# A change to a kernel

A Trainium2 kernel in raw Bass. Each change is traced through the code before it is run; then its result is given, and at the end why.

## The inputs

From the reference program:

~~~python
D_MODEL = 1024
BATCH = 1
SEQ = 512
DEPTH = 2
GRID_W = 64
CTX_LEN = 256
D_MIX = D_MODEL
BRANCH_W = D_MIX // 2
A_HEADS = 8
A_QK = BRANCH_W // (2 * A_HEADS)
A_V = 2 * A_QK
CONV_W = 3
C_HEADS = 8
C_HEAD_DIM = BRANCH_W // C_HEADS
NA_KH = 8
NA_KW = 16
D_GROUPS = 8
D_GROUP_W = BRANCH_W // D_GROUPS
Q_BLOCK = 128
ROPE_BASE = 10000.0
EPS = 1e-6
N_EVEN = (DEPTH + 1) // 2
N_ODD = DEPTH // 2
EVEN_IN = 8 * BRANCH_W
ODD_IN = 6 * BRANCH_W
DEPTH_2 = 1
SSD_HEADS = 8
SSD_HEAD_DIM = 64
SSD_D = SSD_HEADS * SSD_HEAD_DIM
SSD_GROUPS = 2
SSD_STATE = 128
SSD_CONV = 4
SSD_CHUNK = 128
SSD_CONV_DIM = SSD_D + 2 * SSD_GROUPS * SSD_STATE
SSD_COLS = SSD_D + SSD_CONV_DIM + SSD_HEADS
RWKV_HEADS = 8
RWKV_HEAD_DIM = 64
RWKV_D = RWKV_HEADS * RWKV_HEAD_DIM
DECAY_LORA = 64
AAA_LORA = 64
GATE_LORA = 128
RWKV_COLS = 3 * RWKV_D + DECAY_LORA + AAA_LORA + GATE_LORA
RWKV_GN_EPS = 64e-5
D_MIX_2 = SSD_D + RWKV_D
D_IN = SSD_COLS + RWKV_COLS
D_FF = 2816
FFN_CONV = 3
NORM_EPS = 1e-6
def setup_inputs(seed=0):
    out = dict(first_inputs(seed))
    for name, value in second_inputs(seed + 1).items():
        if name != "x":
            out[name + "_2"] = value
    return out
def setup_inputs(seed=0):
    import zlib
    import numpy as np
    out = dict(_drawn_inputs(seed))
    spreads = {}
    factors = {'lam_a': 8.0,
     'rpb_c': 6.343,
     'ssd_conv_b_2': 3.525,
     'ssd_d_2': 3.027,
     'rwkv_w2_2': 8.0,
     'rwkv_a0_2': 4.118,
     'rwkv_k_k_2': 3.667,
     'rwkv_k_a_2': 2.803,
     'rwkv_ln_w_2': 3.634,
     'rwkv_ln_b_2': 8.0,
     'ffn_conv_b_2': 3.793}
    for name, (base, spread) in spreads.items():
        noise = np.random.default_rng([zlib.crc32(name.encode()), seed]).standard_normal(out[name].shape)
        drawn = base * np.exp(spread * noise) if base else spread * noise
        out[name] = __import__('jax').numpy.asarray(drawn.astype(out[name].dtype))
    for name, factor in factors.items():
        out[name] = (out[name] * factor).astype(out[name].dtype)
    return out
~~~

## The kernel

This version passes the check below. Parts that the changes do not touch are left out, as marked.

~~~python
import math
from contextlib import ExitStack
import concourse.bass as bass
import numpy as np
from concourse import mybir
F32 = mybir.dt.float32
F32R = mybir.dt.float32r
ALU = mybir.AluOpType
ACT = mybir.ActivationFunctionType
AX = mybir.AxisListType
P = 128
D = 1024
KD = D // P
S = 512
L = 256
TX = S // P
# ... lines 17 to 20 left out
FT = BW // P
EPS = 1e-6
BANK = 512
# ... lines 24 to 37 left out
RWKV_GN_EPS = 64e-5
# ... lines 39 to 41 left out
    def __init__(self, eng, sem, base=0):
        self.eng, self.sem, self.base, self.n = eng, sem, base, 0
# ... lines 44 to 47 left out
    def link(self, instruction):
        self.inc(instruction)
        self.eng.wait_ge(self.sem, self.base + self.n)
# ... lines 51 to 54 left out
        self.tok = self.at(f"{name}_token_parts", [P, 2, KD, tokens], F32R, self.tok_at)
# ... lines 56 to 58 left out
    def semaphore(self, name):
        handle = self.nc.alloc_semaphore(name)
        self.stage_semaphores.append(handle)
        return handle
# ... lines 63 to 70 left out
def bank(env, b, width=BANK, at=0):
    return env.PS[:, b * BANK + at : b * BANK + at + width]
CW = 256
PASSES = ((0, 0), (0, 1), (1, 0))
class Region:
    def __init__(self, env, prefix, offset):
        self.env, self.prefix, self.offset = env, prefix, offset
# ... lines 78 to 82 left out
    def __init__(self, env, name, source, chunks, parts, ahead=False):
        self.env, self.nc, self.source, self.chunks, self.parts = env, env.nc, source, chunks, parts
        self.hi_done, self.lo_done = env.semaphore(name + "_weights_hi"), env.semaphore(name + "_weights_lo")
# ... lines 86 to 110 left out
    def hi(self, act, i, s, freed=None):
        act.wait_ge(self.env.raw_in[s], self.base[s] + 16 + 16 * i)
        if freed is not None:
            act.wait_ge(*freed)
        self.nc.scalar.copy(self.slot(2 * i + s, s)[:, 0], self.env.raw[s][:]).then_inc(self.hi_done, 1)
    def lo(self, pool, c, s):
        pool.wait_ge(self.hi_done, c + 1)
        parts = self.slot(c, s)
        self.nc.gpsimd.tensor_tensor(parts[:, 1], self.env.raw[s][:], parts[:, 0].bitcast(F32), ALU.subtract).then_inc(
            self.lo_done, 1)
# ... lines 121 to 126 left out
    def transposed(self, s, f, out, tokens, cols=P):
        env = self.env
# ... lines 129 to 137 left out
        env = self.env
        for n, (wp, tp) in enumerate(PASSES):
# ... lines 140 to 148 left out
    wide = [env.at(f"{name}_half{i}", [P, 2, KD, BANK], F32R, offset) for i, offset in enumerate(offsets)]
# ... lines 150 to 155 left out
    done = {unit: n + 1 for n, unit in enumerate(half_tiles)}
    lead_chunks, lead_tokens = lead
    sem = lambda n: env.semaphore(f"{name}_{n}")
    mix_hi, mix_lo, product, squared, based, root_ready, gated, added = (
        sem("mix_hi"), sem("mix_lo"), sem("product"), sem("squared"), sem("based"), sem("root"), sem("gated"), sem("added"))
    resquared, reroot, inverse, scaled, turned, affine_done, hi_done, lo_done, step = (
        sem("resquared"), sem("reroot"), sem("inverse"), sem("scaled"), sem("turned"), sem("affine"), sem("hi_done"), sem("lo_done"),
        sem("step"))
    ss = junk[:, D + 2 * P : D + 2 * P + 4 * tiles].rearrange("p (t x) -> p t x", x=4)
    y, diag = junk[:, 0:D], [junk[:, D + j * P : D + (j + 1) * P] for j in range(2)]
    out = lambda i, h=0, n=2: env.PS[:, (2 * (i % 2) + h) * BANK : (2 * (i % 2) + h + n) * BANK]
    back = lambda i: env.PS[:, (4 + 2 * (i % 2)) * BANK : (6 + 2 * (i % 2)) * BANK].rearrange("p (k t) -> p k t", t=P)
    cols = lambda i: slice(jobs[i][2] * P, (jobs[i][2] + 1) * P)
    part = lambda p, i: env.tok[:, p, :, cols(i)]
# ... lines 170 to 172 left out
        def _(sp):
            for s in range(2):
                sp.wait_ge(ring.lo_done, ring.chunks - 1 + s)
                sp.dma_start(env.raw[s][:], next_ring.source[s]).then_inc(env.raw_in[s], 16)
        @block.gpsimd
        def _(pool):
            for c in range(2, ring.chunks):
                ring.lo(pool, c, c % 2)
            for s in range(2):
                next_ring.lo(pool, s, s)
# ... lines 183 to 187 left out
            def square(i, h):
                if done[i, h] > 1:
                    act.wait_ge(squared, done[i, h] - 1)
                act.wait_ge(product, done[i, h])
                nc.scalar.activation(
                    y[:, h * BANK : (h + 1) * BANK], out(i, h, 1), ACT.Square, scale=D**-0.5, accum_out=ss[:, i, h : h + 1]).then_inc(squared, 1)
            def root(i):
                act.wait_ge(squared, done[i, 1])
                act.wait_ge(based, i + 1)
                nc.scalar.activation(ss[:, i, 1:2], ss[:, i, 1:2], ACT.Sqrt, bias=ss[:, i, 0:1]).then_inc(root_ready, 1)
# ... lines 198 to 207 left out
            def hi(i):
                act.wait_ge(affine_done, i + 1)
                nc.scalar.copy(part(0, i), back(i)).then_inc(hi_done, 1)
# ... lines 211 to 249 left out
            def turn(i):
                x, t = jobs[i][0:2]
                pe.wait_ge(scaled, i + 1)
                if i >= 2:
                    pe.wait_ge(lo_done, i - 1)
                for k in range(KD):
                    m = nc.tensor.matmul(back(i)[:, k, :], x[:, t, k * P : (k + 1) * P], diag[i % 2], start=True, stop=True)
                m.then_inc(turned, 1)
# ... lines 258 to 292 left out
            def invert(i):
                q = ss[:, i, 2:3]
                dve.wait_ge(reroot, i + 1)
                nc.vector.reciprocal(q, q).then_inc(inverse, 1)
            def affine(i):
                gain, shift = jobs[i][4:]
                dve.wait_ge(turned, i + 1)
                m = nc.vector.tensor_tensor(back(i), back(i), wide_column(gain), ALU.mult)
                if shift is not None:
                    st.link(m)
                    m = nc.vector.tensor_tensor(back(i), back(i), wide_column(shift), ALU.add)
                m.then_inc(affine_done, 1)
            def lo(i):
                dve.wait_ge(affine_done, i + 1)
                dve.wait_ge(hi_done, i + 1)
                nc.vector.tensor_tensor(part(1, i), back(i), part(0, i).bitcast(F32), ALU.subtract).then_inc(lo_done, 1)
# ... lines 309 to 342 left out
        rows = mod_row[:, (first + 2 * i) * MW : (first + 2 * i + 2) * MW].rearrange("p (c x) -> p c x", x=MW)
# ... lines 344 to 353 left out
        sem = lambda n: env.semaphore("front_" + n)
        sb = lambda n, shape: ctx.enter_context(nc.sbuf_tensor("front_" + n, shape, F32))
        cond, npre = sb("cond", [P, KD, 32]), sb("npre", [P, 2, KD, 2])
        lam, lam_t, lam_s, ss = sb("lam", [P, 4, A_QK]), sb("lam_t", [P, A_QK]), sb("lam_s", [P, 2]), sb("ss", [P, NT])
# ... lines 358 to 368 left out
        tables_in, swap_ready, rope_done, based, conv_step = sem("tables_in"), sem("swap"), sem("rope_done"), sem("based"), sem("conv_step")
# ... lines 370 to 374 left out
        mod_ready, mod_added, cols_ready, affine = sem("mod_ready"), sem("mod_added"), sem("cols_ready"), sem("affine")
        lam_dot, lam_exp, step = sem("lam_dot"), sem("lam_exp"), sem("step")
        squares, mean_ready, root_ready, scaled, turned, raw_even, raw_odd = (
            sem("squares"), sem("mean"), sem("root"), sem("scaled"), sem("turned"), sem("raw_even"), sem("raw_odd"))
        normed, hi_done, lo_pool, lo_dve = sem("normed"), sem("hi_done"), sem("lo_pool"), sem("lo_dve")
# ... lines 380 to 428 left out
                def lo(j):
                    pool.wait_ge(hi_done, j + 1)
                    pool.wait_ge(normed, j + 1)
                    nc.gpsimd.tensor_tensor(job_part(j, 1), job_norm(j), job_part(j, 0).bitcast(F32), ALU.subtract).then_inc(lo_pool, 1)
# ... lines 433 to 620 left out
                def lo(j):
                    dve.wait_ge(hi_done, j + 1)
                    dve.wait_ge(normed, j + 1)
                    nc.vector.tensor_tensor(job_part(j, 1), job_norm(j), job_part(j, 0).bitcast(F32), ALU.subtract).then_inc(lo_dve, 1)
# ... lines 625 to 692 left out
def load_even_head(eng, head, parts, stack, arrived, which=(0, 1)):
    r = head % (P // A_QK)
    rows = slice(r * A_QK, (r + 1) * A_QK)
    for part in which:
# ... lines 697 to 705 left out
        sem = lambda name: env.semaphore("da_" + name)
        sb = lambda name, shape: ctx.enter_context(nc.sbuf_tensor("da_" + name, shape, F32))
        neg_max, sums, recip, ratio = sb("neg_max", [P, 2]), sb("sums", [P, 2, 2]), sb("recip", [P, 8, 2]), sb("ratio", [P, 1])
# ... lines 709 to 713 left out
        max_ready, exp_done, combined, turned = [sem(f"max{m}") for m in range(2)], [sem(f"exp{m}") for m in range(2)], sem("combined"), sem("turned")
# ... lines 715 to 750 left out
                def turn(u):
                    _, _, _, kts = unit(u)
                    pe.wait_ge(combined, u + 3)
                    pe.wait_ge(turned_out, u + 1)
                    for j in range(len(kts)):
                        r = nc.tensor.transpose(env.PS[:, T0 + j * P : T0 + (j + 1) * P], at[u % 2][:, j * P : (j + 1) * P], env.ident[:])
                    r.then_inc(turned, 1)
# ... lines 758 to 796 left out
                def out(u):
                    hh, qt, _, _ = unit(u)
                    act.wait_ge(pv_ready, u + 3)
                    nc.scalar.activation(
                        O[:, qt, hh * A_V : (hh + 1) * A_V],
                        env.PS[:, O0 + (u % 2) * BANK : O0 + (u % 2) * BANK + A_V],
                        ACT.Copy, scale=recip[:, u % 8, 0:1]).then_inc(o_out, 1)
# ... lines 804 to 830 left out
                def weight(u):
                    dve.wait_ge(dve_step, st.base + st.n)
                    st.inc(nc.vector.scalar_tensor_tensor(
                        ratio[:], recip[:, u % 8, 1:2], env.neg_lam[:], sums[:, u % 2, 0:1], ALU.mult, ALU.mult))
# ... lines 835 to 854 left out
    G = NT * A_HEADS
    with ExitStack() as ctx:
        sem = lambda name: env.semaphore("dp_" + name)
        sb = lambda name, shape: ctx.enter_context(nc.sbuf_tensor("dp_" + name, shape, F32))
        ss = sb("ss", [P, G])
        sq = pT[:, E_K * FT : (E_K + 1) * FT].rearrange("p f t -> p (f t)")
        heads = O[:].rearrange("p t (h d) -> p (t h) d", d=A_V)
        step, mean_ready, root_ready, normed, turned, mixed = (
            sem("step"), sem("mean"), sem("root"), sem("normed"), sem("turned"), sem("mixed"))
        with nc.Block() as block:
            @block.sync
            def _(sp):
                ring.load_rest(sp)
            @block.gpsimd
            def _(pool):
                ring.lo(pool, 0, 0)
                pool.wait_ge(normed, 1)
                ring.lo(pool, 1, 1)
# ... lines 873 to 889 left out
            def _(act):
                for s in range(2):
                    ring.hi(act, 0, s)
                act.wait_ge(mean_ready, 1)
                nc.scalar.activation(ss[:], ss[:], ACT.Sqrt).then_inc(root_ready, 1)
            @block.tensor
            def _(pe):
                pe.wait_ge(normed, 1)
                for f in range(FT):
                    for n, tiles in enumerate((range(TX), range(TX, NT))):
                        for j, t in enumerate(tiles):
                            m = nc.tensor.transpose(bank(env, (2 * f + n) % 8, P, j * P), O[:, t, f * P : (f + 1) * P], env.ident[:])
                        m.then_inc(turned, 1)
# ... lines 903 to 908 left out
        pT, vN = sb(layer, "pT", [P, 5 * FT, ST]), sb(layer, "v", [P, NT, BW])
        flat = pT[:].rearrange("p n t -> p (n t)")
        ring = Ring(env, "even", A["w_in_even"], sum(EVEN_CHUNKS) + 2, env.operands("even", ST), ahead=True)
# ... lines 912 to 927 left out
        mix = [pT[:, g * FT : (g + 1) * FT, :] for g in (E_Q, E_Z)]
        env.ring = Ring(env, "odd", A["w_in_odd"], sum(ODD_CHUNKS) + 4, env.chunk_parts("odd"), ahead=True)
        norm = lambda r: (env.gain[:, 1, :, r], env.shift[:, 1, :, r])
# ... lines 931 to 939 left out
        sem = lambda name: env.semaphore("odd_" + name)
# ... lines 941 to 947 left out
            def _(sp):
                ring.load_rest(sp)
                sp.wait_ge(n_ready, 2 * NT + TX)
                for tensor, source in tables:
                    sp.dma_start(tensor, source).then_inc(tables_in, 16)
                sp.wait_ge(tables_in, 16 * len(tables))
            @block.gpsimd
            def _(pool):
                ring.all_lo(pool, 1)
# ... lines 957 to 1009 left out
    rows = slice(r % 2 * C_HD, (r % 2 + 1) * C_HD)
# ... lines 1011 to 1014 left out
    rows = slice(r % 2 * C_HD, (r % 2 + 1) * C_HD)
# ... lines 1016 to 1022 left out
        sem = lambda name: env.semaphore("ff_" + name)
        token_ready, token_out, feat_ready, mixed, gated, scaled = (
            sem("token"), sem("token_out"), sem("feature"), sem("mixed"), sem("gated"), sem("scaled"))
        hi_done, lo_done = sem("hi_done"), sem("lo_done")
# ... lines 1027 to 1052 left out
            def _(pool):
                for s in range(2):
                    ring.lo(pool, s, s)
# ... lines 1056 to 1087 left out
def stage_neighbourhood(env, pT, kT, vN, parts, stacks, bias, scored, ring):
# ... lines 1089 to 1092 left out
    with ExitStack() as ctx:
        sem = lambda name: env.semaphore("na_" + name)
        sb = lambda name, shape: ctx.enter_context(nc.sbuf_tensor("na_" + name, shape, F32))
# ... lines 1096 to 1098 left out
        top, neg_max, sums, recip = sb("top", [P, 2, 2]), sb("neg_max", [P, 2]), sb("sums", [P, 4, 2]), sb("recip", [P, 16])
        more_bias_in, more_stacked = sem("more_bias_in"), [sem(f"more_stacked{h}") for h in range(2)]
        scores_ready, max_ready, exp_done, turned, turned_out = sem("scores"), sem("max"), sem("exp"), sem("turned"), sem("turned_out")
        pv_ready, o_out, dve_step, inverted, spread = sem("pv"), sem("o_out"), sem("step"), sem("inverted"), sem("spread")
# ... lines 1103 to 1106 left out
        cols = lambda t: slice(t * P, (t + 1) * P)
# ... lines 1108 to 1123 left out
            def _(pool):
                for handle in old:
                    pool.sem_clear(handle)
# ... lines 1127 to 1143 left out
                def turn(u):
                    pe.wait_ge(exp_done, u + 1)
                    if u:
                        pe.wait_ge(turned_out, u)
                    for j in range(NT):
                        r = nc.tensor.transpose(env.PS[:, T0 + j * P : T0 + (j + 1) * P], ex[u % 2][:, cols(j)], env.ident[:])
                    r.then_inc(turned, 1)
# ... lines 1151 to 1221 left out
                def out(n):
                    at = O0 + n % 2 * BANK
                    view = pT[:, O_GN * FT + n // TX, cols(n % TX)]
                    dve.wait_ge(pv_ready, n + 1)
                    dve.wait_ge(spread, n + 1)
                    st.link(nc.vector.tensor_tensor(view, env.PS[:, at + P : at + 2 * P], view, ALU.mult))
                    nc.vector.tensor_tensor(view, env.PS[:, at : at + P], view, ALU.mult).then_inc(o_out, 1)
# ... lines 1229 to 1247 left out
def layer_odd(env):
    nc, A = env.nc, env.A
    with ExitStack() as layer:
        sb = lambda name, shape: layer.enter_context(nc.sbuf_tensor("odd_" + name, shape, F32))
        pT = sb("pT", [P, 3 * FT, S])
# ... lines 1253 to 1283 left out
T_XS, T_B, T_C, T_R, T_K, T_V, T_LO, T_GL = 0, 4, 6, 8, 12, 16, 20, 21
RW_TILES = 14
# ... lines 1286 to 1288 left out
TH = TX * SSD_HEADS
HD = 64
MASKED = 1e30
def stage_second(env, ring, pT, mix, pT_at, rest_at, early, dt_consts, loads):
# ... lines 1293 to 1295 left out
    with ExitStack() as ctx:
        sem = lambda name: env.semaphore("sec_" + name)
        sb = lambda name, shape, dtype=F32: ctx.enter_context(nc.sbuf_tensor("sec_" + name, shape, dtype))
# ... lines 1299 to 1329 left out
        with nc.Block() as block:
# ... lines 1331 to 1424 left out
                def turn(t):
                    pe.wait_ge(normed, t + 1)
                    for f in range(FT):
                        m = nc.tensor.transpose(bank(env, 3, P, f * P), y[:, t % 2, f * P : (f + 1) * P], env.ident[:])
                    m.then_inc(turned, 1)
# ... lines 1430 to 1467 left out
            def _(act):
# ... lines 1469 to 1486 left out
                def norm(t):
# ... lines 1488 to 1490 left out
                    for g in range(2):
                        nc.scalar.activation(
                            junk[:, g * 2 * P : (g + 1) * 2 * P], y[:, t % 2, g * 2 * P : (g + 1) * 2 * P], ACT.Square,
                            accum_out=ss[:, t, g : g + 1]).then_inc(squared, 1)
# ... lines 1495 to 1550 left out
            def _(dve):
                st = Steps(dve, step)
                def convolve(f):
                    dve.wait_ge(based, f + 1)
                    for i in range(3):
                        back = 3 - i
# ... lines 1557 to 1605 left out
                def invert(t):
                    dve.wait_ge(root_ready, t + 1)
                    nc.vector.reciprocal(ss[:, t, :], ss[:, t, :]).then_inc(inverse, 1)
                def mixed(t):
# ... lines 1610 to 1655 left out
CHUNKS = S // RW_CHUNK
G_RB, G_N, G_X, G_AK, G_RK, G_B, G_K, G_A, G_V = range(9)
def head_sums(env, out, src, f):
    nc, C2 = env.nc, env.C2
    for j in range(TX):
        m = nc.tensor.matmul(
            out[32 * j : 32 * (j + 1), :], C2["head"][:, f, :], src[:, j * P : (j + 1) * P], start=f == 0, stop=f == FT - 1)
    return m
def head_spread(env, first_bank, values, f):
    nc, C2 = env.nc, env.C2
    for j in range(TX):
        rows = slice(32 * j, 32 * (j + 1))
        m = nc.tensor.matmul(bank(env, first_bank + j, P, f * P), C2["spread"][rows, f, :], values[rows, :], start=True, stop=True)
    return m
def spread_view(env, first_bank, f):
    banks = env.PS[:, first_bank * BANK : (first_bank + TX) * BANK].rearrange("p (j x) -> p j x", x=BANK)
    return banks[:, :, f * P : (f + 1) * P]
def by_tile(v):
    return v.rearrange("p (j x) -> p j x", x=P)
def stage_rwkv_features(env, pT, W, G, quarter):
    nc, C2 = env.nc, env.C2
    with ExitStack() as ctx:
# ... lines 1678 to 1682 left out
        norm = ctx.enter_context(nc.sbuf_tensor("rwf_norm", [P, P], F32))
# ... lines 1684 to 1686 left out
        u_ready, sig_done, a_done, scaled, g_ready, g_out, sq_done = (
            sem("u"), sem("sig"), sem("a_sig"), sem("scaled"), sem("g"), sem("g_out"), sem("sq"))
        sums_ready, norm_out, inverse_ready, spread_ready, kk_ready = sem("sums"), sem("norm_out"), sem("inverse"), sem("spread"), sem("kk")
        cum_ready, exp_done, step, less_ready = sem("cum"), sem("exp"), sem("step"), sem("less")
        a_ready, b_ready, k_ready, rk_ready, ended = sem("a"), sem("b"), sem("k"), sem("rk"), sem("ended")
        turned, turned_out, bonus_ready = sem("turned"), sem("turned_out"), sem("bonus")
        naturals = [(G_V, v), (G_A, k), (G_B, ended_b), (G_K, ended_k)]
        flat = lambda x: x.rearrange("p f t -> p (f t)")
        chunks = lambda x: x.rearrange("p f (c j) -> p (f c) j", j=RW_CHUNK)
        ends = lambda: W["end"][:].rearrange("p f c -> p (f c)").unsqueeze(2).to_broadcast([P, FT * CHUNKS, RW_CHUNK])
        with nc.Block() as block:
# ... lines 1698 to 1775 left out
            def _(dve):
# ... lines 1777 to 1792 left out
                dve.wait_ge(scaled, FT)
# ... lines 1794 to 1804 left out
                nc.vector.tensor_scalar(chunks(k)[:, :, 0:1], chunks(kkn)[:, :, 0:1], -1.0, None, ALU.mult).then_inc(a_ready, 1)
                dve.wait_ge(step, st.n)
                dve.wait_ge(b_ready, 1)
                nc.vector.tensor_tensor(chunks(ended_b), chunks(bT), ends(), ALU.mult).then_inc(ended, 1)
                nc.vector.tensor_tensor(kT, kT, inv, ALU.mult).then_inc(k_ready, 1)
                dve.wait_ge(k_ready, 1)
                nc.vector.tensor_tensor(chunks(ended_k), chunks(kT), ends(), ALU.mult).then_inc(ended, 1)
# ... lines 1812 to 1814 left out
                dve.wait_ge(turned, TX)
                for f in range(FT):
                    st.inc(nc.vector.tensor_tensor(v[:, f, :], bank(env, f), v[:, f, :], ALU.mult))
# ... lines 1818 to 1824 stand in the diff
        sem = lambda name: env.semaphore("rwc_" + name)
        product, masked = sem("product"), sem("masked")
        first, t1_out, second, x_out, flipped, xt_out, xt_done = ([sem(f"{n}{b}") for b in range(2)] for n in (
            "first", "t1_out", "second", "x_out", "flipped", "xt_out", "xt_done"))
# ... lines 1829 to 1834 stand in the diff
        t1, xt = (lambda b: flat(2 * b)), (lambda b: flat(FT + 2 * b))
        turned = lambda b: xt(b).rearrange("p (a c l) -> p a c l", c=2, l=HD)
        cuts = lambda b: t1(b).rearrange("p (c a l) -> p c a l", c=2, l=HD)
        tiles = lambda v: v.rearrange("p (g l) -> p g l", l=HD)
        pairs = lambda v: v.rearrange("p (a h l) -> p a h l", h=2, l=HD)
        home = lambda n, b: G[:, n, 2 * b : 2 * b + 2, :].rearrange("p t c -> p (t c)")
        eye = lambda n: C2["eye"][:].unsqueeze(1).to_broadcast([P, n, HD])
# ... lines 1842 to 1849 left out
        def done(copy, b, h):
            for c in range(2):
                got = two_banks(4 * b + 2)[half(h)].rearrange("p (a c l) -> p a c l", c=2, l=HD)
                copy(pairs(xt(b))[half(c), :, h, :], got[:, :, c, :]).then_inc(xt_done[b], 1)
        with nc.Block() as block:
            @block.tensor
            def _(pe):
                for p in range(PAIRS):
# ... lines 1858 to 1860 left out
                    for f in (2 * q, 2 * q + 1):
                        out = lambda c, h, at, n: env.PS[half(c), (4 * (p % 2) + 2 * (f % 2) + h) * BANK + at : (4 * (p % 2) + 2 * (f % 2) + h) * BANK + at + n]
                        tok = lambda c: slice(t * P + c * HD, t * P + (c + 1) * HD)
# ... lines 1864 to 1959 left out
                for c in range(1, CHUNKS):
                    tok = slice(c * RW_CHUNK, (c + 1) * RW_CHUNK)
# ... lines 1962 to 1973 left out
                    for f in range(FT):
                        for h in range(2):
                            at = (2 + 2 * (t % 2) + h) * BANK + c % 2 * 256 + f * HD
                            m = nc.tensor.matmul(env.PS[half(h), at : at + HD], state[half(h), f, :], pT[half(h), T_R + f, tok], start=True, stop=True)
# ... lines 1978 to 1980 left out
            def _(pool):
                ends = W["end"][:].rearrange("p f c -> p (f c)").unsqueeze(2).to_broadcast([P, FT * CHUNKS, HD])
                diagonal = pT[:, T_K : T_K + FT, :].rearrange("p f (c l) -> p (f c) l", l=HD)
# ... lines 1984 to 1989 stand in the diff
            def _(act):
                for lv in range(LEVELS - 1):
                    for b in range(2):
                        act.wait_ge(flipped[b], lv + 1)
                        nc.scalar.copy(xt(b), two_banks(4 * b + 2)).then_inc(xt_out[b], 1)
# ... lines 1995 to 1997 left out
                def solved(t):
                    act.wait_ge(w_ready, t + 1)
                    for m in range(2):
                        nc.scalar.copy(w_parts[m][:, t, :].rearrange("p (f h l) -> p f h l", h=2, l=HD), by_pair(0, m)).then_inc(w_out, 1)
                def valued(t):
                    act.wait_ge(n_ready, t + 1)
                    nc.scalar.copy(tokens(0, t), by_chunk(6, 0)).then_inc(n_out, 1)
                    out = y[:, :, t * P : (t + 1) * P].rearrange("p f (c l) -> p f c l", l=HD)
                    nc.scalar.copy(out, by_chunk(6, 1)).then_inc(n_out, 1)
                solved(0)
                for t in range(TX):
                    if t + 1 < TX:
                        solved(t + 1)
# ... lines 2011 to 2018 stand in the diff
                ring.prefetch(sp)
                ring.load_rest(sp)
            @block.vector
            def _(dve):
                for p in range(PAIRS):
                    t, q = p // 2, p % 2
                    dve.wait_ge(product, p + 1)
                    out = G[:, G_RB : G_RK + 1, t, q * 256 : (q + 1) * 256].rearrange("p m (b l) -> p m b l", l=HD)
                    got = env.PS[:, 4 * (p % 2) * BANK : (4 * (p % 2) + 4) * BANK].rearrange("p (b x) -> p b x", x=BANK)[:, :, 0 : 5 * HD]
                    nc.vector.tensor_tensor(
                        out, got.rearrange("p b (m l) -> p m b l", l=HD), C2["masks"][:].unsqueeze(2).to_broadcast([P, 5, 4, HD]), ALU.mult).then_inc(masked, 1)
# ... lines 2030 to 2033 left out
                for lv in range(1, LEVELS):
                    for b in range(2):
                        dve.wait_ge(first[b], lv)
                        nc.vector.tensor_tensor(
                            tiles(t1(b)), tiles(two_banks(4 * b)), C2["level"][:, lv, :].unsqueeze(1).to_broadcast([P, 16, HD]), ALU.mult).then_inc(t1_out[b], 1)
# ... lines 2039 to 2064 left out
                for c in range(1, CHUNKS):
                    if c < CHUNKS - 1:
                        dve.wait_ge(state_ready, c)
                        for h in range(2):
                            new = pT[half(h), 0:FT, c * HD : (c + 1) * HD]
                            got = env.PS[half(h), h * BANK : h * BANK + 256].rearrange("p (f l) -> p f l", l=HD)
                            nc.vector.tensor_tensor(states[(c + 1) % 2][half(h)], got, new, ALU.add).then_inc(state_out, 1)
# ... lines 2072 to 2129 stand in the diff
def stage_ffn_up(env, ring, down_ring, fT, yb, taps, conv_b):
    nc, A = env.nc, env.A
    with ExitStack() as ctx:
        sem = lambda name: env.semaphore("ffu_" + name)
        ready, based, conv_done, gated, product_done, hi_done, lo_done, step = (
            sem("ready"), sem("based"), sem("conv"), sem("gated"), sem("product"), sem("f_hi"), sem("f_lo"), sem("step"))
# ... lines 2136 to 2138 left out
        with nc.Block() as block:
            @block.sync
            def _(sp):
                ring.load_rest(sp)
                ring.prefetch_next(sp, down_ring)
            @block.gpsimd
            def _(pool):
                ring.all_lo(pool, 1)
                for s in range(2):
                    down_ring.lo(pool, s, s)
            @block.tensor
            def _(pe):
                for s in range(2):
                    pe.wait_ge(ring.lo_done, s + 1)
# ... lines 2153 to 2216 left out
def down_tile(env, ring, fT, c, t, by_half=False):
    order = [(r, n, h) for r in range(2) for n in range(3) for h in range(2)]
    for r, n, h in sorted(order, key=lambda x: x[2]) if by_half else order:
        wp, tp = PASSES[n]
# ... lines 2221 to 2227 left out
def stage_ffn_down(env, ring, fT, gate, Y, store):
    nc, A = env.nc, env.A
    with ExitStack() as ctx:
        sem = lambda name: env.semaphore("ffd_" + name)
        ss = ctx.enter_context(nc.sbuf_tensor("ffd_ss", [P, TX, 2], F32))
        multiplied, half_ready, squared, mean_ready, root_ready, updated, half_updated, step = (
# ... lines 2234 to 2237 left out
        cols = lambda h: slice(h * BANK, (h + 1) * BANK)
        with nc.Block() as block:
# ... lines 2240 to 2249 left out
            def _(pool):
                ring.all_lo(pool, 1)
# ... lines 2252 to 2268 left out
            def _(act):
# ... lines 2270 to 2273 left out
                def root(t):
                    act.wait_ge(mean_ready, t + 1)
                    r = ss[:, t, 1:2] if t == LAST else ss[:, t, 0:1]
                    nc.scalar.activation(r, r, ACT.Sqrt, bias=ss[:, t, 0:1] if t == LAST else 0.0).then_inc(root_ready, 1)
# ... lines 2278 to 2318 left out
def layer_second(env):
    nc, A = env.nc, env.A
    with ExitStack() as block2:
        top = nc.sbuf_base
        with ExitStack() as mixers:
            sb = lambda name, shape: mixers.enter_context(nc.sbuf_tensor("mix_" + name, shape, F32))
            post_mix = sb("post_mix", [P, D])
            mix_at = nc.sbuf_base
            mix = sb("mix", [P, KD, S])
# ... lines 2328 to 2338 left out
            stage_second(env, env.ring, pT, mix, pT_at, mix_at + 4 * FT * S, const(EARLY), const(DT), loads)
            region = Region(env, "rw", env.tok_at)
            G, g = region("chunks", [P, 9, TX, BW]), region("g", [P, FT, S])
            quarter = [w[:].rearrange("p k n -> p (k n)").rearrange("p (f t) -> p f t", t=S) for w in env.raw]
            quarter += [G[:, j].rearrange("p t c -> p (t c)").rearrange("p (f t) -> p f t", t=S) for j in range(2)]
            W = {"g": g, "end": sb("end", [P, FT, CHUNKS])}
            stage_rwkv_features(env, pT, W, G, quarter)
# ... lines 2346 to 2359 stand in the diff
        down_ring = Ring(env, "ffd", down, FF_T // 2, env.chunk_parts("ffd"), ahead=True)
        stage_ffn_up(env, env.ring, down_ring, fT, yb, taps, conv_b)
        stage_ffn_down(env, down_ring, fT, post_ffn[:], yb[:].rearrange("p b h t -> p b (h t)"), env.store)
def build_program(nc, A, out):
# ... lines 2364 to 2366 left out
    with ExitStack() as ctx:
        sb = lambda name, shape: ctx.enter_context(nc.sbuf_tensor(name, shape, F32))
        env.PS = ctx.enter_context(nc.psum_tensor("banks", [P, 8 * BANK], F32))
# ... lines 2370 to 2379 left out
        env.raw_in = [ctx.enter_context(nc.semaphore(f"weight_chunk_in{s}")) for s in range(2)]
        env.raw_count = [0, 0]
        env.even_stacked = [ctx.enter_context(nc.semaphore(f"even_stacked{s}")) for s in range(2)]
        env.bias_in = ctx.enter_context(nc.semaphore("na_bias_in"))
# ... lines 2384 to 2402 left out
            def _(sp):
                sp.wait_ge(stored, 16 * (TX + 1))
def chunked(w, width=CW):
    K, N = w.shape
    return np.ascontiguousarray(w.reshape(K // P, P, N // width, width).transpose(2, 1, 0, 3))
# ... lines 2408 to 2421 left out
def dft_constants():
# ... lines 2423 to 2426 left out
    scale = 1.0 / np.sqrt(S * C_HD)
# ... lines 2428 to 2454 left out
def second_arrays(I):
# ... lines 2456 to 2465 left out
    for name, key in (("w0", "rwkv_w0"), ("a0", "rwkv_a0"), ("k_k", "rwkv_k_k"), ("k_a", "rwkv_k_a"), ("ssd_norm", "ssd_norm")):
        a["c2_" + name] = columns(I[key + "_2"][0])
    a["c2_lora"] = np.concatenate([I["rwkv_w2_2"][0], I["rwkv_a2_2"][0]])
    a["c2_g2"] = I["rwkv_g2_2"][0]
    same = np.arange(P)[:, None] // HD == np.arange(P) // HD
    a["c2_r_k"] = np.where(same[:, None], I["rwkv_r_k_2"][0].reshape(FT, P).T[:, :, None], np.float32(0))
# ... lines 2472 to 2478 stand in the diff
    a["ffn_up"] = chunked(up)
    a["ffn_taps"] = I["ffn_conv_w_2"][0].reshape(3, 2, FF_T, P).transpose(3, 1, 2, 0)
    a["ffn_conv_b"] = I["ffn_conv_b_2"][0].reshape(2, FF_T, P).transpose(2, 0, 1)
    a["ffn_down"] = I["ffn_w_down_2"][0].reshape(FF_T // 2, 2, P, D).transpose(0, 2, 1, 3)
    return a
def host_arrays(I):
# ... lines 2485 to 2511 left out
def kernel(**inputs):
# ... lines 2513 to 2517 left out
    A = {k[3:]: nc.dram_tensor(k, v.shape, mybir.dt.from_np(v.dtype), kind="ExternalInput").ap() for k, v in arrays.items()}
# ... lines 2519 to 2522 left out
~~~

## The check

Each version is built for the chip and then run in the instruction-level simulator with its race detector on. The run must end, and the outputs must be finite and agree with the reference within bounds. A version can fail by a data race, a semaphore race, a deadlock, NaN or inf, wrong values, a read of memory that it has not written, or a refusal by the build. The simulator fills memory that was never written with NaN and refuses most reads of bytes that still belong to an earlier tile.

## Change 1, to the kernel above

~~~diff
--- before.py
+++ after.py
@@ -1818,7 +1818,173 @@
 TILES4 = ((0, 0), (0, 1), (1, 0), (1, 1))
 DIAGONAL = ((0, 0), (1, 1), (1, 0), (0, 1))
 half = lambda c: slice(c * HD, (c + 1) * HD)
-def stage_rwkv_core(env, pT, W, G, y, ring):
+LATER_TILES = 2, 3
+def mixed_part(env, p, i):
+    return env.tok[:, p, 0:FT, i * P : (i + 1) * P]
+def mixed_lo(env, mixed, i):
+    hi = mixed_part(env, 0, i).bitcast(F32)
+    return env.nc.gpsimd.tensor_tensor(mixed_part(env, 1, i), mixed[:, :, i * P : (i + 1) * P], hi, ALU.subtract)
+def gained(G):
+    return G[:, G_V]
+def ahead_tile(env, wide, i):
+    for k in range(FT):
+        for n, (wp, tp) in enumerate(PASSES):
+            m = env.nc.tensor.matmul(
+                bank(env, 4 + i), env.tok[:, tp, k, i * P : (i + 1) * P], wide[0][:, wp, k, :], start=k == 0 and n == 0, stop=False)
+    return m
+def stage_out_rest(env, x, gate, gain, mix, ring, wide, next_ring, junk):
+    nc = env.nc
+    sem = lambda n: env.semaphore(f"out2_{n}")
+    mix_hi, mix_lo, product, squared, based, root_ready, gated, added = (
+        sem("mix_hi"), sem("mix_lo"), sem("product"), sem("squared"), sem("based"), sem("root"), sem("gated"), sem("added"))
+    resquared, reroot, inverse, scaled, turned, affine_done, hi_done, lo_done, step = (
+        sem("resquared"), sem("reroot"), sem("inverse"), sem("scaled"), sem("turned"), sem("affine"), sem("hi_done"), sem("lo_done"),
+        sem("step"))
+    ss = junk[:, D + 2 * P : D + 2 * P + 4 * TX].rearrange("p (t x) -> p t x", x=4)
+    y, diag = junk[:, 0:D], [junk[:, D + j * P : D + (j + 1) * P] for j in range(2)]
+    banks = env.PS[:].rearrange("p (b x) -> p b x", x=BANK)
+    own = lambda i: banks[:, i : i + 5 : 4, :]
+    back = lambda i: (own(i) if i < 2 else banks[:, i + 2 : i + 5 : 2, :]).rearrange("p b (k t) -> p b k t", t=P)
+    in_halves = lambda v: v.rearrange("p (b x) -> p b x", x=BANK)
+    cols = lambda i: slice(i * P, (i + 1) * P)
+    part = lambda p, i: env.tok[:, p, :, cols(i)].rearrange("p (b k) t -> p b k t", b=2)
+    wide_gain = gain.rearrange("p (b k) -> p b k", b=2).unsqueeze(3).to_broadcast([P, 2, FT, P])
+    done = lambda i, h: (0 if h else TX) + i + 1
+    with nc.Block() as block:
+        @block.sync
+        def _(sp):
+            for s in range(2):
+                sp.wait_ge(ring.lo_done, ring.chunks - 1 + s)
+                sp.dma_start(env.raw[s][:], next_ring.source[s]).then_inc(env.raw_in[s], 16)
+        @block.gpsimd
+        def _(pool):
+            pool.wait_ge(mix_lo, TX)
+            for c in range(2, ring.chunks):
+                ring.lo(pool, c, c % 2)
+            for s in range(2):
+                next_ring.lo(pool, s, s)
+        @block.scalar
+        def _(act):
+            def square(i, h):
+                n = done(i, h)
+                if n > 1:
+                    act.wait_ge(squared, n - 1)
+                act.wait_ge(product, n)
+                nc.scalar.activation(
+                    y[:, h * BANK : (h + 1) * BANK], bank(env, i + 4 * h), ACT.Square, scale=D**-0.5, accum_out=ss[:, i, h : h + 1]).then_inc(squared, 1)
+            def root(i):
+                act.wait_ge(squared, done(i, 0))
+                act.wait_ge(based, i + 1)
+                nc.scalar.activation(ss[:, i, 1:2], ss[:, i, 1:2], ACT.Sqrt, bias=ss[:, i, 0:1]).then_inc(root_ready, 1)
+            def norm(i):
+                act.wait_ge(added, i + 1)
+                nc.scalar.activation(y, x[:, i, :], ACT.Square, scale=D**-0.5, accum_out=ss[:, i, 2:3]).then_inc(resquared, 1)
+                act.wait_ge(resquared, i + 1)
+                nc.scalar.activation(ss[:, i, 2:3], ss[:, i, 2:3], ACT.Sqrt, bias=env.eps[:]).then_inc(reroot, 1)
+                act.wait_ge(inverse, i + 1)
+                if i >= 2:
+                    act.wait_ge(turned, i - 1)
+                nc.scalar.activation(diag[i % 2], env.ident[:], ACT.Copy, scale=ss[:, i, 2:3]).then_inc(scaled, 1)
+            def hi(i):
+                act.wait_ge(affine_done, i + 1)
+                nc.scalar.copy(part(0, i), back(i)).then_inc(hi_done, 1)
+            for i in range(TX):
+                nc.scalar.copy(env.tok[:, 0, FT:KD, cols(i)], mix[:, :, cols(i)]).then_inc(mix_hi, 1)
+            for i in range(TX):
+                square(i, 1)
+            for s in range(2):
+                next_ring.hi(act, 0, s, (product, TX))
+            for i in range(TX):
+                square(i, 0)
+                root(i)
+                if 2 <= i:
+                    hi(i - 2)
+                norm(i)
+            for i in (TX - 2, TX - 1):
+                hi(i)
+        @block.tensor
+        def _(pe):
+            def turn(i):
+                pe.wait_ge(scaled, i + 1)
+                if i >= 2:
+                    pe.wait_ge(lo_done, i - 1)
+                for k in range(KD):
+                    m = nc.tensor.matmul(back(i)[:, k // FT, k % FT, :], x[:, i, k * P : (k + 1) * P], diag[i % 2], start=True, stop=True)
+                m.then_inc(turned, 1)
+            for i in range(TX):
+                pe.wait_ge(mix_lo, i + 1)
+                for k in range(FT, KD):
+                    for n, (wp, tp) in enumerate(PASSES):
+                        m = nc.tensor.matmul(
+                            bank(env, 4 + i), env.tok[:, tp, k, cols(i)], wide[0][:, wp, k, :], start=False, stop=k == KD - 1 and n == 2)
+                m.then_inc(product, 1)
+            pe.wait_ge(ring.lo_done, ring.chunks)
+            for i in range(TX):
+                for k in range(KD):
+                    if i >= 2 and k == 2:
+                        turn(i - 2)
+                    for n, (wp, tp) in enumerate(PASSES):
+                        m = nc.tensor.matmul(
+                            bank(env, i), env.tok[:, tp, k, cols(i)], wide[1][:, wp, k, :], start=k == 0 and n == 0, stop=k == KD - 1 and n == 2)
+                m.then_inc(product, 1)
+            for n in range(4):
+                c, f = n // 2, n % 2
+                if f == 0:
+                    pe.wait_ge(next_ring.lo_done, c + 1)
+                    pe.wait_ge(*((added, TX) if c else (lo_done, LEAD // P)))
+                for k in range(KD):
+                    if (n, k) == (0, FT):
+                        turn(TX - 2)
+                    if (n, k) == (2, 2):
+                        turn(TX - 1)
+                    for i, (wp, tp) in enumerate(PASSES):
+                        nc.tensor.matmul(
+                            bank(env, n, LEAD), next_ring.parts[c][:, wp, k, f * P : (f + 1) * P], env.tok[:, tp, k, 0:LEAD],
+                            start=k == 0 and i == 0, stop=k == KD - 1 and i == 2)
+        @block.vector
+        def _(dve):
+            st = Steps(dve, step)
+            def residual(i):
+                r = ss[:, i, 1:2]
+                dve.wait_ge(squared, done(i, 0))
+                nc.vector.tensor_scalar(ss[:, i, 0:1], ss[:, i, 0:1], EPS, None, ALU.add).then_inc(based, 1)
+                dve.wait_ge(root_ready, i + 1)
+                st.link(nc.vector.reciprocal(r, r))
+                nc.vector.scalar_tensor_tensor(own(i), own(i), r, in_halves(gate), ALU.mult, ALU.mult).then_inc(gated, 1)
+                dve.wait_ge(gated, i + 1)
+                nc.vector.tensor_tensor(in_halves(x[:, i, :]), own(i), in_halves(x[:, i, :]), ALU.add).then_inc(added, 1)
+            def invert(i):
+                q = ss[:, i, 2:3]
+                dve.wait_ge(reroot, i + 1)
+                nc.vector.reciprocal(q, q).then_inc(inverse, 1)
+            def affine(i):
+                dve.wait_ge(turned, i + 1)
+                nc.vector.tensor_tensor(back(i), back(i), wide_gain, ALU.mult).then_inc(affine_done, 1)
+            def lo(i):
+                dve.wait_ge(affine_done, i + 1)
+                dve.wait_ge(hi_done, i + 1)
+                nc.vector.tensor_tensor(part(1, i), back(i), part(0, i).bitcast(F32), ALU.subtract).then_inc(lo_done, 1)
+            for i in range(TX):
+                dve.wait_ge(mix_hi, i + 1)
+                hi = env.tok[:, 0, FT:KD, cols(i)].bitcast(F32)
+                nc.vector.tensor_tensor(env.tok[:, 1, FT:KD, cols(i)], mix[:, :, cols(i)], hi, ALU.subtract).then_inc(mix_lo, 1)
+            residual(0)
+            invert(0)
+            residual(1)
+            invert(1)
+            affine(0)
+            lo(0)
+            residual(2)
+            affine(1)
+            lo(1)
+            invert(2)
+            residual(3)
+            affine(2)
+            lo(2)
+            invert(3)
+            affine(3)
+            lo(3)
+def stage_rwkv_core(env, pT, W, G, mixed, y, ring):
     nc, C2 = env.nc, env.C2
     PAIRS = 2 * TX
     with ExitStack() as ctx:
@@ -1829,6 +1995,7 @@
         w_ready, w_out, qm_ready, qm_out, z_ready, z_out, n_ready, n_out = (
             sem("w"), sem("w_out"), sem("qm"), sem("qm_out"), sem("z"), sem("z_out"), sem("n"), sem("n_out"))
         spread, state_ready, state_out, y_ready, y_out = sem("diag"), sem("state"), sem("state_out"), sem("y"), sem("y_out")
+        mixed_hi = sem("mixed_hi")
         col = lambda h: slice(h * HD, (h + 1) * HD)
         flat = lambda s: pT[:, s : s + 2, :].rearrange("p n t -> p (n t)")
         raw = [w[:].rearrange("p k n -> p (k n)") for w in env.raw]
@@ -1984,6 +2151,9 @@
                 pool.wait_ge(product, PAIRS)
                 pool.wait_ge(x_out[1], 1)
                 nc.gpsimd.tensor_tensor(diagonal, eye(FT * CHUNKS), ends, ALU.mult).then_inc(spread, 1)
+                for i in LATER_TILES:
+                    pool.wait_ge(mixed_hi, i - LATER_TILES[0] + 1)
+                    mixed_lo(env, mixed, i)
                 for s in range(2):
                     ring.lo(pool, s, s)
             @block.scalar
@@ -2011,8 +2181,17 @@
                     if t:
                         valued(t - 1)
                 valued(TX - 1)
+                for i in LATER_TILES:
+                    nc.scalar.copy(mixed_part(env, 0, i), mixed[:, :, i * P : (i + 1) * P]).then_inc(mixed_hi, 1)
                 for s in range(2):
                     ring.hi(act, 0, s)
+                for i in range(LATER_TILES[0]):
+                    nc.scalar.copy(mixed_part(env, 0, i), mixed[:, :, i * P : (i + 1) * P])
+                for f in range(FT):
+                    nc.scalar.activation(gained(G)[:, f, :], W["g"][:, f, :], ACT.Copy, scale=C2["ln_w"][:, f : f + 1])
+                for f in range(FT):
+                    v = pT[:, T_V + f, :]
+                    nc.scalar.activation(v, v, ACT.Identity, bias=C2["ln_b"][:, f : f + 1])
             @block.sync
             def _(sp):
                 sp.wait_ge(z_ready, TX)
@@ -2072,58 +2251,75 @@
                     if c % 2 == 0:
                         output(c // 2 - 1)
                 output(TX - 1)
-def stage_rwkv_post(env, pT, W, G, y, ring):
+def stage_rwkv_post(env, pT, W, G, y, mixed, ring, wide):
     nc, C2 = env.nc, env.C2
     old = env.retired(ring)
     with ExitStack() as ctx:
         sem = lambda name: env.semaphore("rwp_" + name)
-        var = ctx.enter_context(nc.sbuf_tensor("rwp_var", [P, P], F32))
-        mean_ready, centred, squared, sums_ready, var_ready, root_ready, inverse_ready, spread_ready, normed, shifted = (
-            sem("mean"), sem("centred"), sem("squared"), sem("sums"), sem("var"), sem("root"), sem("inverse"), sem("spread"), sem("normed"), sem("shifted"))
-        sq = G[:, G_RB]
+        var, warm = (ctx.enter_context(nc.sbuf_tensor("rwp_" + n, [P, w], F32)) for n, w in (("var", P), ("warm", 1)))
+        mean_ready, centred, squared, sums_ready, var_ready, root_ready, inverse_ready, spread_ready, normed, weighted = (
+            sem("mean"), sem("centred"), sem("squared"), sem("sums"), sem("var"), sem("root"), sem("inverse"), sem("spread"), sem("normed"), sem("weighted"))
+        shifted, mixed_done = sem("shifted"), sem("mixed_done")
+        sq = G[:, G_N]
         with nc.Block() as block:
             @block.tensor
             def _(pe):
                 for f in range(FT):
                     nc.tensor.matmul(bank(env, f), C2["mean"][:], y[:, f, :], start=True, stop=True).then_inc(mean_ready, 1)
-                pe.wait_ge(centred, 1)
                 for f in range(FT):
                     pe.wait_ge(squared, f + 1)
-                    m = head_sums(env, bank(env, 4, P), sq[:, f, :], f)
+                    m = head_sums(env, bank(env, 0, P), sq[:, f, :], f)
                 m.then_inc(sums_ready, 1)
+                ahead_tile(env, wide, LATER_TILES[0])
                 pe.wait_ge(inverse_ready, 1)
                 for f in range(FT):
-                    head_spread(env, 4, var, f).then_inc(spread_ready, 1)
+                    head_spread(env, 0, var, f).then_inc(spread_ready, 1)
+                for i in LATER_TILES[1:]:
+                    ahead_tile(env, wide, i)
+                for i in range(LATER_TILES[0]):
+                    pe.wait_ge(mixed_done, i + 1)
+                    ahead_tile(env, wide, i)
             @block.vector
             def _(dve):
                 for f in range(FT):
                     dve.wait_ge(mean_ready, f + 1)
                     nc.vector.tensor_tensor(y[:, f, :], y[:, f, :], bank(env, f), ALU.subtract).then_inc(centred, 1)
+                    v = pT[:, T_V + f, :]
+                    nc.vector.tensor_tensor(v, v, W["g"][:, f, :], ALU.mult).then_inc(shifted, 1)
+                def weight(f):
+                    dve.wait_ge(centred, f + 1)
+                    dve.wait_ge(squared, f + 1)
+                    nc.vector.tensor_tensor(y[:, f, :], y[:, f, :], gained(G)[:, f, :], ALU.mult).then_inc(weighted, 1)
+                weight(0)
+                weight(1)
                 dve.wait_ge(sums_ready, 1)
-                nc.vector.tensor_scalar(var[:], bank(env, 4, P), 1.0 / HD, RWKV_GN_EPS, ALU.mult, ALU.add).then_inc(var_ready, 1)
+                nc.vector.tensor_scalar(var[:], bank(env, 0, P), 1.0 / HD, RWKV_GN_EPS, ALU.mult, ALU.add).then_inc(var_ready, 1)
+                weight(2)
                 dve.wait_ge(root_ready, 1)
                 nc.vector.reciprocal(var[:], var[:]).then_inc(inverse_ready, 1)
-                dve.wait_ge(centred, FT)
+                weight(3)
                 dve.wait_ge(spread_ready, FT)
                 for f in range(FT):
-                    nc.vector.scalar_tensor_tensor(
-                        by_tile(y[:, f, :]), by_tile(y[:, f, :]), C2["ln_w"][:, f : f + 1], spread_view(env, 4, f), ALU.mult, ALU.mult).then_inc(normed, 1)
+                    dve.wait_ge(weighted, f + 1)
+                    nc.vector.tensor_tensor(by_tile(y[:, f, :]), by_tile(y[:, f, :]), spread_view(env, 0, f), ALU.mult).then_inc(normed, 1)
+                dve.wait_ge(shifted, FT)
                 for f in range(FT):
                     dve.wait_ge(normed, f + 1)
-                    nc.vector.scalar_tensor_tensor(
-                        y[:, f, :], y[:, f, :], C2["ln_b"][:, f : f + 1], pT[:, T_V + f, :], ALU.add, ALU.add).then_inc(shifted, 1)
-                for f in range(FT):
-                    dve.wait_ge(shifted, f + 1)
-                    nc.vector.tensor_tensor(y[:, f, :], y[:, f, :], W["g"][:, f, :], ALU.mult)
+                    nc.vector.tensor_tensor(y[:, f, :], y[:, f, :], pT[:, T_V + f, :], ALU.add)
             @block.scalar
             def _(act):
+                nc.scalar.activation(warm[:], env.eps[:], ACT.Sqrt)
                 for f in range(FT):
                     act.wait_ge(centred, f + 1)
                     nc.scalar.activation(sq[:, f, :], y[:, f, :], ACT.Square).then_inc(squared, 1)
                 act.wait_ge(var_ready, 1)
                 nc.scalar.activation(var[:], var[:], ACT.Sqrt).then_inc(root_ready, 1)
+                for s in range(2):
+                    ring.hi(act, 1, s)
             @block.gpsimd
             def _(pool):
+                for i in range(LATER_TILES[0]):
+                    mixed_lo(env, mixed, i).then_inc(mixed_done, 1)
                 for handle in old:
                     pool.sem_clear(handle)
     env.release(old)
@@ -2346,14 +2542,12 @@
             y = mix[:, FT:KD, :]
             wide, chunks = weight_halves(env, "out2", (env.tok_at + 8 * KD * S, pT_at))
             ring = Ring(env, "out2", A["w_out_2"], D // CW, chunks, ahead=True)
-            stage_rwkv_core(env, pT, W, G, y, ring)
-            stage_rwkv_post(env, pT, W, G, y, ring)
             env.operands("ffn", S)
+            stage_rwkv_core(env, pT, W, G, mix[:, 0:FT, :], y, ring)
+            stage_rwkv_post(env, pT, W, G, y, mix[:, 0:FT, :], ring, wide)
             junk = pT[:, 16:20, :].rearrange("p f t -> p (f t)")
             env.ring = Ring(env, "ffu", A["ffn_up"], FF_T, env.chunk_parts("ffu"), ahead=True)
-            stage_out(
-                env, "out2", [(env.X, TX, 0, post_mix[:], env.pre_ffn[:], None)], [mix[:, 0:FT, :], mix[:, FT:KD, :]],
-                ring, wide, env.ring, (2, LEAD), 2 * TX - 2, junk)
+            stage_out_rest(env, env.X, post_mix[:], env.pre_ffn[:], y, ring, wide, env.ring, junk)
         fT = env.at("ffn_f_parts", [P, 2, FF_T, S], F32R, top)
         yb = env.at("ffn_conv", [P, 2, 2, S], F32, env.tok_at + 8 * KD * S)
         down = A["ffn_down"].rearrange("c p r n -> c p (r n)").rearrange("c p (k n) -> c p k n", n=CW)
@@ -2472,7 +2666,7 @@
     a["c2_dt_bias"], a["c2_a_log"] = np.tile(I["ssd_dt_bias_2"][0], TX), np.tile(I["ssd_a_log_2"][0], TX)
     a["c2_ssd_d"] = np.repeat(I["ssd_d_2"][0], HD)
     a["c2_ln_w"], a["c2_ln_b"] = columns(I["rwkv_ln_w_2"][0]), columns(I["rwkv_ln_b_2"][0])
-    a["w_out_2"] = chunked(I["w_out_2"][0])
+    a["w_out_2"] = chunked(I["w_out_2"][0])[[2, 3, 0, 1]]
     a["pre_mix"], a["pre_ffn"] = columns(I["pre_mix_norm_2"][0]), columns(I["pre_ffn_norm_2"][0])
     a["post_mix"], a["post_ffn"] = I["post_mix_norm_2"][0], I["post_ffn_norm_2"][0]
     up = I["ffn_w_up_2"][0].reshape(D, 2, FF_T, P).transpose(0, 2, 1, 3).reshape(D, 2 * D_FF)
~~~

### Trace

1. The diff in order.
 - New helpers `mixed_part`, `mixed_lo`, `gained`, `ahead_tile`: `env.tok[:, p, 0:FT]`, `G[:, G_V]`, banks 4 to 7, `wide[0]`.
 - New `stage_out_rest`, replacing `stage_out` for "out2": all eight banks, `junk`, `env.tok`, 17 semaphores, and new orders on ScalarE, TensorE and VectorE.
 - `stage_rwkv_core`: semaphore `mixed_hi`; ScalarE and GpSimd gain the mixed copies, `gained(G)`, and `ln_b` added to `pT[:, T_V + f]`.
 - `stage_rwkv_post`: `sq` moves to `G_N`, sums and spread move to banks 0 to 3, `weight`, `weighted`, `mixed_done`, `warm`, `ring.hi(act, 1, s)`, `ahead_tile`.
 - `layer_second`: `env.operands("ffn", S)` moves ahead of the core; new calls.
 - `w_out_2` chunks are reordered `[[2, 3, 0, 1]]`.

2. Do the aliased bytes fit? G starts at `env.tok_at` with slots of TX*BW = 2048 floats. `env.tok` is [P, 2, 8, 512], 8192 floats, so G slots 0 to 3: hi tiles k 0..3 are slot 0 (`G_RB`), hi k 4..7 slot 1 (`G_N`), lo k 0..3 slot 2 (`G_X`), lo k 4..7 slot 3. `wide[0]` at `tok_at + 8 * KD * S` = 32768 bytes covers slots 4 to 7. `G_V` is slot 8 and outside both. `sq` in slot 1 misses the mixed parts in slots 0 and 2. The layout is consistent.

3. Is slot 0 dead when ScalarE copies the later mixed tiles in the core? The copies follow `valued(TX - 1)`, which waits `n_ready` for TX. Where `tokens(0, t)` lives and what the `z` matmuls read are in left-out lines. This stays open and cannot carry the verdict.

4. Post, bank use. The removed `pe.wait_ge(centred, 1)` guarded nothing further: PE waits `squared` 1, and ScalarE squared f = 0 only after `centred` 1, so VectorE has finished with bank 0 before `head_sums` writes it. `head_spread` into banks 0..3 follows `inverse_ready`, which follows `sums_ready`, hence `squared` 4 and `centred` 4, and the read of bank 0 that made `var`. `ahead_tile` uses banks 4 to 7, which no other engine touches there. Closed.

5. Post, values. Before: (y*rstd*ln_w + ln_b + v)*g. Now: y*(g*ln_w)*rstd + (v + ln_b)*g, equal. `weight(f)` waits `squared` f+1, so ScalarE has read y first. The last additions wait `shifted` 4 and `normed` f+1. `mixed_done` 1 and 2 gate ahead tiles 0 and 1. `ring.hi(act, 1, s)` writes `wide[1]`, at pT slots 0..15, while post touches pT slots 16..19. Nothing collides.

6. Weight order. With chunks 2, 3 first, `wide[0]` holds output columns 512..1023 and feeds bank 4+i; `wide[1]` holds 0..511 and feeds bank i. `own(i)` lists bank i then i+4, matching `gate` and x. `done(i, 1)` = i+1 and `done(i, 0)` = 5+i match the PE product order. The accumulation in bank 4+i begins in `ahead_tile` with start and continues with `start=False`; no other matmul in between targets those banks. Consistent.

7. Bank reuse in `turn`. `back(0)` is banks 0, 4; `back(1)` 1, 5; `back(2)` 4, 6; `back(3)` 5, 7. `turn(2)` waits `lo_done` 1 and `scaled` 3, freeing bank 4 and bank 6. `turn(3)` waits `lo_done` 2 and `scaled` 4, freeing 5 and 7. Safe.

8. Start of `stage_out_rest`. VectorE fills `mix_lo` to 4 from `mix_hi`; PE gives `product` 1..4; ScalarE runs `square(i, 1)` to `squared` 4. Pool, after `mix_lo` 4, makes chunks 2 and 3; SP then loads the next ring; `next_ring.hi` waits `product` 4. All are reachable.

9. Trips i = 0 and 1. PE gives `product` 5 and 6. ScalarE: `square(0,0)` gives `squared` 5, and `root(0)` waits `based` 1. VectorE `residual(0)` gives `based` 1, then `added` 1. ScalarE `norm(0)` gives `reroot` 1, VectorE `invert(0)` answers, and `scaled` is 1. Trip 1 likewise reaches `based` 2, `added` 2, `inverse` 2, `scaled` 2. PE at i = 2, k = 2 runs `turn(0)`, `turned` 1, and finishes with `product` 7. VectorE runs `affine(0)`, giving `affine_done` 1.

10. Trip i = 2, where the queues cross. The VectorE order is `affine(0)`, `lo(0)`, `residual(2)`. `lo(0)` holds at `dve.wait_ge(hi_done, i + 1)`, that is `hi_done` 1. The ScalarE order is `square(2, 0)`, `root(2)`, then `if 2 <= i: hi(i - 2)`. Does `root(2)` pass before `hi(0)`? It has `act.wait_ge(based, i + 1)`, that is `based` 3.

11. Who raises `based` to 3? Only `.then_inc(based, 1)` inside `residual`, and the third comes from `residual(2)`, behind `lo(0)` on VectorE. Who raises `hi_done` to 1? Only `hi(0)`, behind `root(2)` on ScalarE; the later `hi(TX - 2)` and `hi(TX - 1)` are further back. At this point `based` is 2 and `hi_done` is 0. Waits are taken in program order on each engine, and the Trainium skill describes both queues as strict FIFO. The two engines wait on each other.

12. Could another engine break the cycle? Pool and SP increment neither semaphore. PE finishes tiles 2 and 3, since `turn(1)` needs only `scaled` 2, then stops at `lo_done` or the next ring's `lo_done`. Nothing frees either side.

13. Weighing: the open point of step 3 is only possible and rests on unseen lines. The cycle of steps 10 and 11 is fixed by program order and occurs on every schedule: VectorE in `lo(0)` waits for ScalarE's `hi(0)`, while ScalarE in `root(2)` waits for VectorE's `residual(2)`. The forecast is a hang in `stage_out_rest`.

Verdict before the run: it deadlocks (chance of passing: 3 in 100).

### Result

The version deadlocked.

~~~text
DeadlockException: Deadlock detected!
simulate(): machine quiescent with 40 timeline(s) still parked — deadlock:
  core 0 I-13622: parked on SemWait { wait: SyncWait { sync_type: semaphore, id: 217, ant_name: Some("out2_based"), wait_mode: sem_ge_imm, wait_value: Some(3), wait_reg: None }, receive_overhead_ns: 8 }
  core 0 I-13822: parked on SemWait { wait: SyncWait { sync_type: semaphore, id: 228, ant_name: Some("out2_lo_done"), wait_mode: sem_ge_imm, wait_value: Some(2), wait_reg: None }, receive_overhead_ns: 29 }
[cut]
~~~

## Trying a fix

Steps 10 and 11 found this fault: `out2_based` 3 is the wait of ScalarE's `root(2)`. `out2_lo_done` 2 is PE, likely at `LEAD // P`, starved by the same cycle. The printed order hides three more: `lo(1)` blocks `invert(2)` and `residual(3)`, and `lo(2)` blocks `invert(3)`. VectorE's order has to follow ScalarE's.

~~~diff
--- before.py
+++ after.py
@@ -1974,13 +1974,13 @@
             invert(1)
             affine(0)
+            residual(2)
             lo(0)
-            residual(2)
             affine(1)
-            lo(1)
             invert(2)
             residual(3)
+            lo(1)
             affine(2)
+            invert(3)
             lo(2)
-            invert(3)
             affine(3)
             lo(3)
~~~

`root(2)`, `hi(0)`, `norm(2)`, `root(3)`, `hi(1)`, `norm(3)` and `hi(2)` now each find their VectorE partner ahead of any wait on a later ScalarE step. PE gets `lo_done` 2 before `turn(2)`, which `affine(2)` needs. The exchanged calls use different banks: `own(2)` is 2 and 6 against `back(0)` at 0 and 4, `own(3)` is 3 and 7 against 1 and 5. The remaining risk is a race that the hang hid. Chance of passing: 82 in 100.

The patched version passed the check.

The run confirms that the reordered VectorE calls clear the first cycle and leave none behind, with no race reported; the patched version was not run on a chip. It cures the fault, adds no wait and keeps the whole change; it gives up only the earlier issue of `lo(0)`, `lo(1)` and `lo(2)`. No run tested the exchanges singly. PE's place, put as "likely", is certain: the only other wait for `lo_done` 2 is in `turn(3)`, which lies behind `turn(2)`, whose `lo_done` 1 was unmet.

## Why change 1 failed

The deciding rule is this: with in-order queues, two waits on two engines never end when the only increment that each needs stands behind the other wait. The Trainium skill's PSUM page calls both queues strict FIFO, and its hang page lists unsatisfiable waits as a cause, so a chip would hang too (not run). The issue order of `stage_out`, which passed before the change, lies largely in left-out lines.

The trace in hindsight. The forecast was right, and steps 10 and 11 decided it. Step 12 left PE at "`lo_done` or the next ring's `lo_done`"; the message settles that it is `lo_done`, at 2, so the next ring's first wait had passed. The trace stopped at the first cycle and did not follow those of the later trips. Step 3 rested on left-out lines about `tokens(0, t)` and the slot 0 reads. The patched version keeps those core copies unchanged and passed with the race detector on, so the simulator found no race there.

To carry over. When a software pipeline across two in-order engines is reordered, write both issue orders side by side and, for every trip, check that each wait's increment is not queued behind a wait that only a later step of the waiting engine can satisfy, directly or through another engine. After one cycle is found, follow the later trips too, because moving a single call may expose the next.
